# A change to a kernel

A Trainium2 kernel in raw Bass. Each change is traced through the code before it is run; then its result is given, and at the end why.

## The inputs

From the reference program:

~~~python
D_MODEL = 1024
BATCH = 1
SEQ = 256
DEPTH = 2
CHUNK = 64
N_META = 16
N_MIXERS = 2
EPS = 1e-6
GLA_HEADS = 4
GLA_KEY = D_MODEL // 2
GLA_DK = GLA_KEY // GLA_HEADS
GLA_DV = D_MODEL // GLA_HEADS
GLA_GATE_RANK = 16
GLA_TAU = 16.0
GLA_IN = 2 * GLA_KEY + 2 * D_MODEL
ATT_HEADS = 8
ATT_HEAD_DIM = D_MODEL // ATT_HEADS
KV_LATENT = 256
IDX_HEADS = 8
IDX_DIM = 64
TOPK_MAX = 256
Q_BLOCK = 128
DSA_IN = ATT_HEADS * ATT_HEAD_DIM + KV_LATENT + IDX_HEADS * IDX_DIM + IDX_DIM + IDX_HEADS
REL_BUCKETS = 32
REL_MAX_DIST = 128
D_FF = -(-(8 * D_MODEL) // (3 * 256)) * 256
N_GLA = (DEPTH + 1) // 2
N_DSA = DEPTH // 2
PAD = Q_BLOCK - N_META
N_A_LAYERS = DEPTH // 2
N_B_LAYERS = DEPTH - N_A_LAYERS
RMS_EPS = 1e-6
GN_EPS = 1e-5
ROPE_THETA = 10000.0
MASK_VALUE = -1e30
RET_HEADS = 4
RET_QK_DIM = D_MODEL // RET_HEADS
RET_V_DIM = 2 * D_MODEL // RET_HEADS
RET_IN = 2 * RET_HEADS * RET_QK_DIM + 2 * RET_HEADS * RET_V_DIM
MLA_HEADS = 8
MLA_NOPE = 128
MLA_ROPE = 64
def setup_inputs(seed=0):
    out = dict(first_inputs(seed))
    for name, value in second_inputs(seed + 1).items():
        if name != "x":
            out[name + "_2"] = value
    return out
def setup_inputs(seed=0):
    import zlib
    import numpy as np
    out = dict(_drawn_inputs(seed))
    spreads = {}
    factors = {'dsa_g_kv': 3.716,
     'norm_mix_g_2': 4.569,
     'norm_ffn_g_2': 4.986,
     'ret_gn_g_2': 8.0,
     'mla_norm_kv_g_2': 8.0,
     'mla_kv_a_norm_g_2': 8.0,
     'mla_q_a_norm_g_2': 8.0,
     'final_g_2': 2.783}
    for name, (base, spread) in spreads.items():
        noise = np.random.default_rng([zlib.crc32(name.encode()), seed]).standard_normal(out[name].shape)
        drawn = base * np.exp(spread * noise) if base else spread * noise
        out[name] = __import__('jax').numpy.asarray(drawn.astype(out[name].dtype))
    for name, factor in factors.items():
        out[name] = (out[name] * factor).astype(out[name].dtype)
    return out
~~~

## The kernel

This version passes the check below. Parts that the changes do not touch are left out, as marked.

~~~python
from contextlib import ExitStack
import numpy as np
import concourse.bass as bass
from concourse import mybir
F32 = mybir.dt.float32
F32R = mybir.dt.float32r
ALU = mybir.AluOpType
ACT = mybir.ActivationFunctionType
AX = mybir.AxisListType.X
P = 128
T = 272
NM = 16
TQ = 256
D = 1024
KC = 8
FF = 2816
FC = 22
WIN = (0, 16, 144)
NKEY = (144, 272)
# ... lines 20 to 25 stand in the diff
OUT_OF_REACH = -2.0e38
TAKEN = -3.0e38
NI = (272, 256, 128)
I0 = (0, 16, 144)
DOFF = (0, 272, 528)
DW = 656
C_ID, C_COSR, C_SINR, C_COSM, C_SINM, C_SCAN, C_END = 0, 128, 400, 672, 944, 1216, 1488
# ... lines 33 to 36 left out
    def activation(self, *a, **k):
        return lambda e: e.activation(*a, **k)
    def tensor_tensor(self, *a, **k):
        return lambda e: e.tensor_tensor(*a, **k)
    def tensor_scalar(self, *a, **k):
        return lambda e: e.tensor_scalar(*a, **k)
    def scalar_tensor_tensor(self, *a, **k):
        return lambda e: e.scalar_tensor_tensor(*a, **k)
    def tensor_copy(self, *a, **k):
        return lambda e: e.tensor_copy(*a, **k)
    def memset(self, *a, **k):
        return lambda e: e.memset(*a, **k)
    def reciprocal(self, *a, **k):
        return lambda e: e.reciprocal(*a, **k)
# ... lines 51 to 60 left out
    def transpose(self, *a, **k):
        return lambda e: e.transpose(*a, **k)
    def dma_start(self, *a, **k):
        return lambda e: e.dma_start(*a, **k)
NOTED = Noted()
class Lane:
    def __init__(self, sem):
        self.sem, self.ops, self.n, self.have = sem, [], 0, {}
    def wait(self, *toks):
        for t in toks:
# ... lines 71 to 75 left out
            sem, v = t
            if self.have.get(sem.name, 0) < v:
                self.have[sem.name] = v
                self.ops.append((None, sem, v))
    def do(self, fn, *toks):
        self.wait(*toks)
        self.n += 1
        self.ops.append((fn(NOTED), self.sem, 1))
        return (self.sem, self.n)
    def go(self, fn, *toks):
        self.wait(*toks)
        self.ops.append((fn(NOTED), None, 0))
    def dma(self, fn, sem, count, *toks):
        self.wait(*toks)
        self.ops.append((fn(NOTED), sem, 16))
        count[sem.name] = count.get(sem.name, 0) + 16
        return (sem, count[sem.name])
    def play(self, eng):
        for fn, sem, v in self.ops:
            if fn is None:
                eng.wait_ge(sem, v)
            elif sem is None:
                fn(eng)
            else:
                fn(eng).then_inc(sem, v)
class Ring:
    def __init__(self, bufs):
        self.bufs, self.free, self.idle = bufs, [None] * len(bufs), list(range(len(bufs)))
    def take(self):
        i = self.idle.pop(0)
        return i, self.bufs[i], self.free[i]
    def give(self, i, *toks):
        self.free[i] = list(toks)
        self.idle.append(i)
# ... lines 110 to 112 left out
    def add(self, gen):
        self.q.append(gen)
# ... lines 115 to 120 left out
    def until(self, cond):
        n = 0
        while not cond():
            n += 1
            assert self.q and n < 1000
            self.step()
# ... lines 127 to 131 left out
def when(cond):
    while not cond():
        yield
class X:
    def __init__(self, hi, lo, n):
        self.hi, self.lo, self.tok = hi, lo, [None] * n
def build(nc, A, out):
    ctx = ExitStack()
    with ctx:
        def sb(name, shape, dt=F32):
            return ctx.enter_context(nc.sbuf_tensor(name, shape, dt))
        def sem(name):
            return ctx.enter_context(nc.semaphore(name))
        h = sb("h", [P, KC, T])
        xh = sb("xh", [P, KC, T], F32R)
        xl = sb("xl", [P, KC, T], F32R)
# ... lines 148 to 168 stand in the diff
        pe, act, dve, pool = (Lane(sem(n)) for n in ("s_pe", "s_act", "s_dve", "s_pool"))
        sp = Lane(None)
        dcount = {}
        s_raw = [sem(f"s_raw{i}") for i in range(NRAW)]
        s_cst, s_tab, s_row, s_stage, s_bd, s_br, s_a2, s_out = (
            sem(n) for n in ("s_cst", "s_tab", "s_row", "s_stage", "s_bd", "s_br", "s_a2", "s_out"))
        s_xs = [sem(f"s_x{i}") for i in range(2)]
        s_dk = [sem(f"s_dk{i}") for i in range(2)]
        lin = Ring(psum[0:4])
        aux = Ring(psum[4:8])
        tr = Ring(tmp)
        rr = Ring(rst)
        sr = Ring(ssq)
        tasks = Tasks(6)
        ident = cst[:, C_ID:C_ID + P]
        gcol, off = {}, 0
# ... lines 185 to 187 left out
        def G(c):
            return gains[:, c:c + 1]
        class Arena:
            def __init__(self):
                self.at = 0
            def __call__(self, *shape):
                n = int(np.prod(shape))
                v = arena[:, self.at:self.at + n]
                self.at += n
                assert self.at <= NAR, self.at
                if len(shape) == 2:
                    v = v.rearrange("p (a b) -> p a b", a=shape[0])
                if len(shape) == 3:
                    v = v.rearrange("p (a b c) -> p a b c", a=shape[0], b=shape[1])
                return v
        def lasts():
            return [(q.sem, q.n) for q in (pe, act, dve, pool) if q.n]
        slabs = []
        def wslab(W, r0, kc, c0, cols=256):
# ... lines 207 to 312 left out
        class Unit:
            pass
        class Stream:
# ... lines 316 to 326 stand in the diff
                if s >= len(slabs):
                    return
                r = s % NRAW
                for view, src in slabs[s][0]:
# ... lines 331 to 409 stand in the diff
            return [t1, t2]
        h_tok = [None] * KC
        def gained(x, g, k, n0, free):
            t1 = act.do(lambda e: e.activation(x.hi[:, k, n0:T], h[:, k, n0:T], ACT.Copy, scale=G(g + k)),
                        h_tok[k], t_gain, free)
            t2 = dve.do(lambda e: e.scalar_tensor_tensor(
                x.lo[:, k, n0:T], h[:, k, n0:T], G(g + k), x.hi[:, k, n0:T].bitcast(F32),
                ALU.mult, ALU.subtract), h_tok[k], t_gain, t1, free)
            x.tok[k] = [t1, t2]
        sq_reader, sq_turn = [None, None], [0]
        class Squares:
# ... lines 421 to 435 stand in the diff
            def plain(self, srcs, toks):
                buf = self.buf[:, 0:self.n]
                self.last = pool.do(lambda e: e.tensor_tensor(buf, srcs[0], srcs[1], ALU.add), toks, self.free)
                for s in srcs[2:]:
                    self.last = pool.do(lambda e, s=s: e.tensor_tensor(buf, buf, s, ALU.add), self.last)
            def total(self):
                self.bank, self.ps, free = aux.take()
                ps, buf, n = self.ps, self.buf, self.n
                self.tok = pe.do(lambda e: e.matmul(ps[:, 0:n], ones[:, :], buf[:, 0:n], start=True, stop=True),
                                 self.last, free, t_const)
                sr.give(self.i, self.tok)
            def root(self, width, eps, dst, free):
                ps, n = self.ps, self.n
# ... lines 449 to 455 stand in the diff
                aux.give(self.bank, t)
                return t
        class Norm:
            def __init__(self, n0, xs=()):
                self.n0, self.xs = n0, xs
# ... lines 461 to 475 stand in the diff
            for k in range(u.n):
                pe.wait(x.tok[k0 + k])
                for m, (a, b) in enumerate(((u.hi, x.hi), (u.hi, x.lo), (u.lo, x.hi))):
# ... lines 479 to 488 left out
        def chunk(x, n0, n1, k0=0):
            u = W.next()
            i, ps, free = grab(lin)
            pe.wait(free)
            t = mm3(ps, u, x, n0, n1, k0, True, True)
            tasks.step()
            return i, ps, t
        def wide(x, n0, n1, parts, evac):
            for j in range(4):
                got = [grab(lin) for _ in range(2)]
                k0 = 0
                for p in range(parts):
                    for c, (i, ps, free) in enumerate(got):
                        u = W.next()
                        if p == 0:
                            pe.wait(free)
# ... lines 505 to 507 left out
                    k0 += u.n
        def add_h(n0, norm, was):
            def evac(j, i, ps, t):
# ... lines 511 to 517 stand in the diff
            i, ps, f = aux.take()
            pe.wait(tok, f)
            for w in range(3):
# ... lines 521 to 523 left out
            t2 = act.do(lambda e: e.activation(dst[:, 1:3, :], ps[:, P:3 * P].rearrange("p (a b) -> p a b", a=2),
# ... lines 525 to 527 left out
        xin = X(xh, xl, KC)
        x_free = [None]
        def ffn(norm, n0, after):
            n = T - n0
            y = X(ah, al, FC)
            y_free = lasts()
            for j in range(FC // 2):
                got = []
                for c in range(4):
# ... lines 537 to 542 stand in the diff
                    ia, ta, fa = grab(tr)
                    ib, tb, fb = grab(tr)
                    t = dve.do(lambda e: e.tensor_tensor(ta[:, 0:n], pg[:, 0:n], rbc[:, n0:T], ALU.mult),
# ... lines 546 to 548 left out
                    t1 = dve.do(lambda e: e.tensor_tensor(ta[:, 0:n], pu[:, 0:n], rbc[:, n0:T], ALU.mult), tu, t)
# ... lines 550 to 553 left out
            x_free[0] = (pe.sem, pe.n)
# ... lines 555 to 557 left out
        for k in range(KC):
            i, ps, free = aux.take()
            pe.wait(t_x, t_meta, t_id, free)
# ... lines 561 to 594 stand in the diff
        got = {}
        SEG = ((0, 0, NM), (1, 0, 64), (1, 64, 128), (2, 0, 64), (2, 64, 128))
        def gates():
            for c in range(4):
                yield from room(aux)
                i, ps, f = aux.take()
# ... lines 601 to 607 stand in the diff
            yield
            t = act.do(lambda e: e.activation(zb, za, ACT.Abs), t_zz)
            t = act.do(lambda e: e.activation(zb, zb, ACT.Exp, scale=-1.0), t)
            t = act.do(lambda e: e.activation(zb, zb, ACT.Ln, bias=one[:, :]), t)
            yield
            t = dve.do(lambda e: e.scalar_tensor_tensor(za, za, 0.0, zb, ALU.min, ALU.subtract), t)
            for c in range(4):
                t_cum = dve.do(lambda e: e.tensor_tensor_scan(
                    zb[:, c, :], cst[:, C_SCAN:C_SCAN + T], za[:, c, :], 0.0, ALU.mult, ALU.add), t, t_cst)
            yield
            dve.wait(t_cum)
            dve.do(lambda e: e.tensor_tensor(za[:, :, 0:NM], zb[:, :, 0:NM],
                                             zb[:, :, NM - 1:NM].broadcast_to([P, 4, NM]), ALU.subtract))
            for c in range(4):
                zc = zb[:, c, NM:T].rearrange("p (c n) -> p c n", n=64)
                t = dve.do(lambda e: e.tensor_tensor(
                    za[:, c, NM:T].rearrange("p (c n) -> p c n", n=64), zc, zc[:, :, 63:64].broadcast_to([P, 4, 64]),
                    ALU.subtract))
            yield
            t_e = act.do(lambda e: e.activation(za, za, ACT.Exp, scale=-1.0 / 16), t)
            act.do(lambda e: e.activation(et[:, :, 0:1], zb[:, :, NM - 1:NM], ACT.Exp, scale=1.0 / 16), t_cum)
            got["et"] = act.do(lambda e: e.activation(et[:, :, 1:5], zb[:, :, 79:T:64], ACT.Exp, scale=1.0 / 16))
            yield from when(lambda: t_k[3] is not None)
            t_kd = dve.do(lambda e: e.tensor_tensor(kf, kf, za, ALU.mult), t_e, t_k)
            yield
            for c in range(4):
                def put(t, t2, c=c):
# ... lines 635 to 641 stand in the diff
                i, ps, f = aux.take()
                t = pe.do(lambda e: e.matmul(
# ... lines 644 to 653 stand in the diff
                if g % 2:
                    yield
            yield from when(lambda: t_q[c] is not None)
            raw_O = []
            for v in range(2):
                yield from room(aux)
                i, ps, f = aux.take()
                pe.wait(f, t_q[c])
# ... lines 662 to 671 stand in the diff
                sq.add(O[:, 2 * c + v, :], raw_O[v])
            read = sq.last
            yield
            yield from room(aux)
            sq.total()
            yield from room(rr)
# ... lines 678 to 683 stand in the diff
            rr.give(j, t_O[2 * c + 1])
        def v_chunk(c, x, t_vt, vt, free, zero, scaled):
            i, ps, t = x
            j, tb, f = grab(tr)
            if scaled:
                t = dve.do(lambda e: e.tensor_tensor(tb[:, :], ps[:, 0:T], rbc[:, :], ALU.mult), t, f)
            else:
                t = act.do(lambda e: e.activation(tb[:, :], ps[:, 0:T], ACT.Copy), t, f)
            lin.give(i, t)
            def put(f, t):
# ... lines 694 to 702 stand in the diff
            v_chunk(c, chunk(xin, 0, T), t_vt, vt, None, t_zv, True)
        for c in range(4):
            tasks.add(gla_head(c))
        for c in range(4):
            i, ps, t = chunk(xin, 0, T)
# ... lines 708 to 738 stand in the diff
        ar = Arena()
        Ef = ar(2176)
        qi = Ef[:, 0:1024].rearrange("p (a b) -> p a b", a=4)
# ... lines 742 to 745 left out
        KT = ar(KC, T)
        vt = ar(3, D)
        acc = ar(2, T)
# ... lines 749 to 756 stand in the diff
        brow = KT.rearrange("p a b -> p (a b)")[0:8, 2 * T:4 * T]
        rb = KT[0:32, 4, 0:8]
        start = lasts()
# ... lines 760 to 762 left out
        t_zv = pool.do(lambda e: e.memset(vt[:, 0, :], 0.0), start)
        got = {}
# ... lines 765 to 781 left out
        def index_weights(t):
# ... lines 783 to 787 left out
            yield
            got["w8"] = dve.do(lambda e: e.tensor_copy(
                w8, ps[:, 0:256].rearrange("p (b n) -> p b n", b=2)[:, :, 120:128]), t)
# ... lines 791 to 802 stand in the diff
        lin.give(i, t_ki)
        cx = X(ah[:, 8:10, :], al[:, 8:10, :], 2)
        t_c = []
# ... lines 806 to 810 left out
        def normed(srcs, toks, n, width, g, x, n0, free):
            yield from room(sr)
            sq = Squares(n)
            for s, t in zip(srcs, toks):
                sq.add(s, t)
            read = sq.last
            yield
            yield
            yield from room(aux)
            sq.total()
            yield from room(rr)
# ... lines 822 to 833 stand in the diff
            c, m = hd // 2, hd % 2
            yield from when(lambda: "w8" in got and (hd == 0 or t_acc[1][hd - 1] is not None)
                            and len(aux.idle) >= 2 and len(tr.idle) >= 2)
# ... lines 837 to 885 left out
        t_K, t_vt = [None] * 8, [None] * 8
        def heads(u, evac):
            for g in range(4):
# ... lines 889 to 891 left out
                pe.wait(free)
# ... lines 893 to 904 left out
        def attend(hd, y, y_free, ready, logits, bias_of, scale, done):
# ... lines 906 to 963 left out
            pe.wait(f, t_t, t_vt[hd])
            for b in range(2):
                for w in range(b + 2):
                    t = pe.do(lambda e: e.matmul(ps[:, b * P:(b + 1) * P], vt[:, w, hd * P:(hd + 1) * P],
# ... lines 968 to 974 stand in the diff
            i, ps, t = chunk(xin, NM, T)
            tasks.until(lambda: qr_.idle)
            jq, q, f = qr_.take()
# ... lines 978 to 980 left out
            last = []
# ... lines 982 to 988 left out
        x_free[0] = (pe.sem, pe.n)
        tasks.drain()
        new = Norm(NM, [(xin, gcol["norm_ffn"] + 8, NM)])
        wide(y, NM, T, 1, add_h(NM, new, norm.read))
        norm = ffn(new, NM, lambda: Norm(NM))
        ar = Arena()
        start = lasts()
        cs, sn = ar(T), ar(T)
        kq = ar(16, T)
        vt = ar(3, 2 * D)
        dkr = Ring([ar(DW) for _ in range(2)])
        Sr = Ring([ar(DW) for _ in range(2)])
        stage = vt[:, 2, 0:D]
        t_pad = pool.do(lambda e: e.memset(stage, 0.0), start)
        t_stage = act.dma(lambda e: e.dma_start(stage[0:NM, :], A["meta_2"]), s_stage, dcount, t_pad)
        new = Norm(0, [(xin, gcol["norm_mix_g_2"], 0)])
        for k in range(KC):
            i, ps, f = aux.take()
            t = pe.do(lambda e, ps=ps, k=k: e.transpose(ps[:, 0:P], stage[:, k * P:(k + 1) * P], ident), t_stage, f)
            t = act.do(lambda e, ps=ps, k=k: e.activation(h[:, k, 0:NM], ps[:, 0:NM], ACT.Copy), t, h_tok[k])
# ... lines 1009 to 1014 stand in the diff
                norm.tok, h_tok[k], norm.read, stage_done)
            new.free = (dve.sem, dve.n)
            new.feed(k)
        norm = new
        t_zv = pool.do(lambda e: e.memset(vt[:, 0, :], 0.0), start)
        t_kq, t_vt, t_O = [None] * 8, [None] * 16, [None] * 16
        OC = [(2 * (v // 4) + v % 4) if v % 4 < 2 else (8 + 2 * (v // 4) + v % 4 - 2) for v in range(16)]
# ... lines 1022 to 1038 left out
        def ret_head(hd):
# ... lines 1040 to 1044 left out
            for w in range(3):
                yield from room(aux)
                i, ps, f = aux.take()
                pe.wait(f, t_kq[hd], t_kq[4 + hd])
# ... lines 1049 to 1059 left out
            for v in range(4):
# ... lines 1061 to 1063 left out
                pe.wait(f, t_s, t_vt[c])
# ... lines 1065 to 1089 left out
            sq = Squares(T)
            for v in range(4):
                sq.add(o[v], tt[v])
            read = sq.last
            yield
            yield
            yield from room(aux)
            sq.total()
            yield from room(rr)
# ... lines 1099 to 1104 stand in the diff
        for hd in range(4):
            for c in (hd, 4 + hd):
# ... lines 1107 to 1129 stand in the diff
        vt = ar(3, D)
        Ef = ar(4 * NE)
# ... lines 1132 to 1141 stand in the diff
        xk = X(ah[:, 0:8, :], al[:, 0:8, :], KC)
# ... lines 1143 to 1161 stand in the diff
            t = dve.do(lambda e, ps=ps, c=c: e.tensor_tensor(ck[:, c, :], ps[:, 0:T], rbc[:, :], ALU.mult), t, start)
            lin.give(i, t)
            t_c.append(t)
        tasks.add(normed([ck[:, c, :] for c in range(4)], t_c, T, 512.0, gcol["mla_kv_a_norm_g_2"], xc, 0, start))
        p1 = chunk(xk, 0, T)
        p2 = chunk(xk, 0, T)
        t_km = rope(p1, p2, 0, T, cs, sn, kr[:, 0, :], kr[:, 1, :], [got["cs"], start])
        for a in range(2):
            for g in range(4):
                t_km = pool.do(lambda e, a=a, g=g: e.tensor_copy(km[32 * g:32 * g + 32, 4 * a + g, :],
# ... lines 1172 to 1180 stand in the diff
            i, ps, t = chunk(xc, 0, T)
            t_K[hd] = act.do(lambda e, ps=ps, hd=hd: e.activation(KT[:, hd, :], ps[:, 0:T], ACT.Copy), t, start)
            lin.give(i, t_K[hd])
# ... lines 1184 to 1186 left out
        for a in range(2):
            p1 = chunk(xq, NM, T)
            p2 = chunk(xq, NM, T)
# ... lines 1190 to 1192 left out
        y_free = lasts()
        for hd in range(8):
# ... lines 1195 to 1200 left out
            def logits(b, ps, f, hd=hd, q=q, t=t, last=last):
# ... lines 1202 to 1204 left out
                pe.wait(f, t, t_K[hd], t_qr[a], t_km)
# ... lines 1206 to 1212 left out
        tasks.drain()
        new = Norm(NM, [(xin, gcol["norm_ffn_g_2"] + 8, NM)])
        wide(y, NM, T, 1, add_h(NM, new, norm.read))
        norm = ffn(new, NM, lambda: Norm(NM))
        ar = Arena()
# ... lines 1218 to 1223 stand in the diff
                h[:, k, NM:T], h[:, k, NM:T], G(gcol["final_g_2"] + k), rbc[:, NM:T], ALU.mult, ALU.mult),
                norm.tok, h_tok[k], norm.read))
        for half in range(2):
# ... lines 1227 to 1239 left out
        sp.wait(t_out)
# ... lines 1241 to 1282 left out
    chunk = np.where(np.arange(T) < NM, 0, 1 + (np.arange(T) - NM) // 64)
    size = (NM, P, P)
    for hd in range(4):
# ... lines 1286 to 1302 left out
    arrays, A = {}, {}
# ... lines 1304 to 1307 left out
        A[name] = nc.dram_tensor("in_" + name, a.shape, F32, kind="ExternalInput").ap()
# ... lines 1309 to 1312 left out
~~~

## The check

Each version is built for the chip and then run in the instruction-level simulator with its race detector on. The run must end, and the outputs must be finite and agree with the reference within bounds. A version can fail by a data race, a semaphore race, a deadlock, NaN or inf, wrong values, a read of memory that it has not written, or a refusal by the build. The simulator fills memory that was never written with NaN and refuses most reads of bytes that still belong to an earlier tile.

## Change 1, to the kernel above

~~~diff
--- before.py
+++ after.py
@@ -20,6 +20,7 @@
 MASKED = (80, 208)
 NRAW = 3
 NUNIT = 4
+NFIRST = 5
 AHEAD = 3
 LB = 544
 BIG = 1.0e30
@@ -148,21 +149,21 @@
         ah = sb("ah", [P, FC, T], F32R)
         al = sb("al", [P, FC, T], F32R)
         raw = [sb(f"raw{i}", [P, 2048]) for i in range(NRAW)]
-        uh = [sb(f"uh{i}", [P, 1024], F32R) for i in range(NUNIT)]
+        uh = [sb(f"uh{i}", [P, 1024], F32R) for i in range(NFIRST)]
         ul = [sb(f"ul{i}", [P, 1024], F32R) for i in range(NUNIT)]
         cst = sb("cst", [P, C_END])
         gains = sb("gains", [P, P])
-        grow = sb("grow", [P, P])
         ones = sb("ones", [P, P])
         eps6 = sb("eps6", [P, 1])
         eps5 = sb("eps5", [P, 1])
         one = sb("one", [P, 1])
+        spare = sb("spare", [P, 1])
         rbc = sb("rbc", [P, T])
         rst = [sb(f"rst{i}", [P, T]) for i in range(2)]
         ssq = [sb(f"ssq{i}", [P, T]) for i in range(3)]
         sqt = sb("sqt", [P, 2, T])
         tmp = [sb(f"tmp{i}", [P, T]) for i in range(6)]
-        NAR = 14672
+        NAR = 13772
         arena = sb("arena", [P, NAR])
         psum = [ctx.enter_context(nc.psum_tensor(f"ps{i}", [P, 512], F32)) for i in range(8)]
         biasd = nc.dram_tensor("bias_rows", (8, P * (LB + 1)), F32, kind="Internal").ap()
@@ -316,11 +317,10 @@
             def __init__(self):
                 self.units = [(s, j, len(u) == j + 1) for s, (_, u) in enumerate(slabs) for j in range(len(u))]
                 self.loaded = {}
-                self.made = []
+                self.first, self.made = [], []
                 self.taken = 0
-                self.slot_free = [None] * NUNIT
+                self.free = []
                 self.raw_free = [None] * NRAW
-                self.last_split = {}
                 for s in range(NRAW):
                     self.load(s)
             def load(self, s):
@@ -331,79 +331,116 @@
                     dst = view(raw[r])
                     self.loaded[s] = sp.dma(lambda e, d=dst, x=src: e.dma_start(d, x), s_raw[r], dcount,
                                             self.raw_free[r])
-            def split(self, i):
+            def split_first(self):
+                i = len(self.first)
                 s, j, last = self.units[i]
                 view, kc = slabs[s][1][j]
                 src = view(raw[s % NRAW])
-                slot = i % NUNIT
-                hi, lo = uh[slot], ul[slot]
-                free = self.slot_free[slot]
+                hi, lo = uh[i % NFIRST], ul[i % NUNIT]
+                free = self.free[i - NFIRST] if i >= NFIRST else None
                 u = Unit()
                 n = 8 if kc in ("pad", "twice", "four") else 6 if kc == "heads" else kc
                 u.hi = hi[:, 0:n * P].rearrange("p (k n) -> p k n", k=n)
                 u.lo = lo[:, 0:n * P].rearrange("p (k n) -> p k n", k=n)
-                u.n, u.slot = n, slot
-                pieces = [(src, lambda t: t)]
+                u.n, u.slot = n, i
+                u.pieces = [(src, lambda t: t)]
                 zero = None
                 if kc == "pad":
                     pool.do(lambda e, a=hi: e.memset(a[:, :].bitcast(F32), 0.0), free)
                     zero = pool.do(lambda e, a=lo: e.memset(a[:, :].bitcast(F32), 0.0))
-                    pieces = [(src, lambda t: t[:, :, 0:16])]
+                    u.pieces = [(src, lambda t: t[:, :, 0:16])]
                 if kc == "twice":
-                    pieces = [(src, lambda t, g=g: t[:, :, 64 * g:64 * g + 64]) for g in range(2)]
+                    u.pieces = [(src, lambda t, g=g: t[:, :, 64 * g:64 * g + 64]) for g in range(2)]
                 if kc == "four":
-                    pieces = [(src, lambda t, g=g: t[:, :, 32 * g:32 * g + 32]) for g in range(4)]
+                    u.pieces = [(src, lambda t, g=g: t[:, :, 32 * g:32 * g + 32]) for g in range(4)]
                 if kc == "heads":
-                    pieces = [(src[:, g], lambda t, g=g: t[:, :, 32 * g:32 * g + 32]) for g in range(4)]
-                for a, pick in pieces:
-                    t_hi = act.do(lambda e, o=pick(u.hi), a=a: e.activation(o, a, ACT.Copy),
-                                  self.loaded[s], free, zero)
+                    u.pieces = [(src[:, g], lambda t, g=g: t[:, :, 32 * g:32 * g + 32]) for g in range(4)]
+                u.free = [self.loaded[s], free, zero]
+                for a, pick in u.pieces:
+                    u.tok = act.do(lambda e, o=pick(u.hi), a=a: e.activation(o, a, ACT.Copy), u.free)
+                self.first.append(u)
+            def split_second(self):
+                i = len(self.made)
+                s, j, last = self.units[i]
+                u = self.first[i]
+                for a, pick in u.pieces:
                     t_lo = dve.do(lambda e, o=pick(u.lo), a=a, b=pick(u.hi).bitcast(F32):
-                                  e.tensor_tensor(o, a, b, ALU.subtract), self.loaded[s], free, zero, t_hi)
-                u.tok = [t_hi, t_lo]
+                                  e.tensor_tensor(o, a, b, ALU.subtract), u.free, u.tok,
+                                  self.free[i - NUNIT] if i >= NUNIT else None)
+                u.tok = [u.tok, t_lo]
                 if last:
-                    self.raw_free[s % NRAW] = [t_hi, t_lo]
+                    self.raw_free[s % NRAW] = u.tok
                     self.load(s + NRAW)
                 self.made.append(u)
+            def ahead(self, first, second):
+                while len(self.first) < min(first, len(self.units)):
+                    self.split_first()
+                while len(self.made) < min(second, len(self.units)):
+                    self.split_second()
             def next(self):
-                while len(self.made) < min(self.taken + AHEAD, len(self.units)):
-                    self.split(len(self.made))
+                self.ahead(self.taken + AHEAD + 1, self.taken + AHEAD)
                 u = self.made[self.taken]
                 self.taken += 1
                 return u
             def done(self, u, tok):
-                self.slot_free[u.slot] = [tok]
+                if u.slot == len(self.free):
+                    self.free.append(None)
+                self.free[u.slot] = tok
         dve.do(lambda e: e.memset(ones[:, :], 1.0))
         dve.do(lambda e: e.memset(eps6[:, :], 1e-6))
         dve.do(lambda e: e.memset(eps5[:, :], 1e-5))
         t_const = dve.do(lambda e: e.memset(one[:, :], 1.0))
+        act.do(lambda e: e.activation(spare[:, 0:1], one[:, :], ACT.Copy), t_const)
         ar = Arena()
-        stage = ar(3, D)
+        kf = ar(4, T)
+        qf = ar(4, T)
+        O = ar(KC, T)
+        stage = arena[:, 0:3 * D].rearrange("p (a b) -> p a b", a=3)
+        Sr = Ring([ar(5, 256) for _ in range(3)])
+        grow = ar(P)
+        et = ar(4, 5)
+        kdt = ar(3, 512)
+        vt = ar(3, D)
+        a2, ha = kdt[:, 0, :], kdt[:, 1, 0:T]
         t_pad = pool.do(lambda e: e.memset(stage[:, 0, :], 0.0))
         t_id = sp.dma(lambda e: e.dma_start(cst[:, 0:P], A["c_tab"][:, 0:P]), s_cst, dcount)
         t_x = []
         for b in range(2):
             t_x.append(sp.dma(lambda e, b=b: e.dma_start(stage[:, 1 + b, :], A["x"][0, b * P:(b + 1) * P, :]),
                               s_xs[b], dcount))
-        W = Stream()
+        s_row0 = sem("s_row0")
         r0 = 0
+        rows = []
         for name, n in ROWS:
             src = A[name]
             if len(src.shape) == 2:
                 src = src.rearrange("a (k n) -> (a k) n", n=P)
             else:
                 src = src.rearrange("(k n) -> k n", n=P)
-            t_row = act.dma(lambda e, r0=r0, n=n, s=src: e.dma_start(grow[r0:r0 + n, :], s), s_row, dcount)
-            if r0 == 0:
-                t_meta = act.dma(lambda e: e.dma_start(stage[0:NM, 0, :], A["meta"]), s_stage, dcount, t_pad)
+            rows.append((r0, n, src))
             r0 += n
         assert r0 == P
-        t_cst = act.dma(lambda e: e.dma_start(cst[:, P:C_END], A["c_tab"][:, P:C_END]), s_tab, dcount)
+        t_row0 = act.dma(lambda e: e.dma_start(grow[0:16, :], rows[0][2]), s_row0, dcount)
+        t_meta = act.dma(lambda e: e.dma_start(stage[0:NM, 0, :], A["meta"]), s_stage, dcount, t_pad)
+        W = Stream()
+        for r0, n, src in rows[1:]:
+            t_row = sp.dma(lambda e: e.dma_start(grow[r0:r0 + n, :], src), s_row, dcount)
+        t_cst = sp.dma(lambda e: e.dma_start(cst[:, P:C_END], A["c_tab"][:, P:C_END]), s_tab, dcount)
+        t_z2 = pool.do(lambda e: e.memset(a2, 0.0))
+        t_zv = pool.do(lambda e: e.memset(vt[:, 0, :], 0.0))
+        t_a2 = act.dma(lambda e: e.dma_start(a2[0:16, :], A["gla_w_a2"][0]), s_a2, dcount, t_z2)
         def grab(ring):
             tasks.until(lambda: ring.idle)
             return ring.take()
         def split_into(x, k, src, n0, n1, *toks):
             t1 = act.do(lambda e: e.activation(x.hi[:, k, n0:n1], src, ACT.Copy), *toks)
+            t2 = dve.do(lambda e: e.tensor_tensor(x.lo[:, k, n0:n1], src, x.hi[:, k, n0:n1].bitcast(F32),
+                                                  ALU.subtract), *toks, t1)
+            x.tok[k] = [t1, t2]
+            return [t1, t2]
+        def split_steps(x, k, src, n0, n1, *toks):
+            t1 = act.do(lambda e: e.activation(x.hi[:, k, n0:n1], src, ACT.Copy), *toks)
+            yield
             t2 = dve.do(lambda e: e.tensor_tensor(x.lo[:, k, n0:n1], src, x.hi[:, k, n0:n1].bitcast(F32),
                                                   ALU.subtract), *toks, t1)
             x.tok[k] = [t1, t2]
@@ -421,15 +458,16 @@
             def __init__(self, n):
                 self.i, self.buf, self.free = sr.take()
                 self.n, self.k, self.last, self.pending = n, 0, None, None
-            def add(self, src, tok):
+            def add(self, src, tok, by=None):
+                by = by or pool
                 buf, n = self.buf[:, 0:self.n], self.k
                 if n == 0:
-                    self.last = pool.do(lambda e: e.tensor_tensor(buf, src, src, ALU.mult), tok, self.free)
+                    self.last = by.do(lambda e: e.tensor_tensor(buf, src, src, ALU.mult), tok, self.free)
                 else:
                     i = sq_turn[0] % 2
                     sq_turn[0] += 1
                     sq = sqt[:, i, 0:self.n]
-                    t = pool.do(lambda e: e.tensor_tensor(sq, src, src, ALU.mult), tok, sq_reader[i])
+                    t = by.do(lambda e: e.tensor_tensor(sq, src, src, ALU.mult), tok, sq_reader[i])
                     self.last = pool.do(lambda e: e.tensor_tensor(buf, buf, sq, ALU.add), t, self.last)
                     sq_reader[i] = self.last
                 self.k += 1
@@ -449,7 +487,7 @@
                 t = act.do(lambda e: e.activation(dst, ps[:, 0:n], ACT.Sqrt, bias=eps[:, :], scale=1.0 / width),
                            self.tok, t_const, free)
                 aux.give(self.bank, t)
-                return dve.do(lambda e: e.reciprocal(dst, dst), t)
+                return t
             def mean(self, width, dst, free):
                 ps, n = self.ps, self.n
                 t = act.do(lambda e: e.activation(dst, ps[:, 0:n], ACT.Copy, scale=1.0 / width), self.tok, free)
@@ -461,15 +499,18 @@
                 self.sq = Squares(T - n0)
                 self.free = (dve.sem, dve.n) if dve.n else None
                 self.tok = None
-            def feed(self, k):
+            def feed(self, k, by=None):
                 for x, g, n0 in self.xs:
                     gained(x, g, k, n0, x_free[0])
-                self.sq.add(h[:, k, self.n0:T], h_tok[k])
+                self.sq.add(h[:, k, self.n0:T], h_tok[k], by)
                 self.read = self.sq.last
             def root(self):
                 tasks.until(lambda: aux.idle)
                 self.sq.total()
-                self.tok = self.sq.root(float(D), eps6, rbc[:, self.n0:T], self.free)
+                self.rms = self.sq.root(float(D), eps6, rbc[:, self.n0:T], self.free)
+            def ready(self):
+                dst = rbc[:, self.n0:T]
+                self.tok = dve.do(lambda e: e.reciprocal(dst, dst), self.rms)
         def mm3(ps, u, x, n0, n1, k0, first, last):
             n = n1 - n0
             pe.wait(u.tok)
@@ -511,7 +552,7 @@
                 h_tok[j] = dve.do(lambda e: e.tensor_tensor(h[:, j, n0:T], h[:, j, n0:T], ps[:, 0:T - n0], ALU.add),
                                   t, was)
                 lin.give(i, h_tok[j])
-                norm.feed(j)
+                norm.feed(j, dve if j >= 6 else None)
             return evac
         def to_tokens(src, tok, dst, free, zero, put):
             yield from room(aux)
@@ -537,6 +578,8 @@
                     got.append(chunk(xin, n0, T))
                     if j == 0 and c == 0:
                         norm.root()
+                    if j == 0 and c == 1:
+                        norm.ready()
                 for c in range(2):
                     (ig, pg, tg), (iu, pu, tu) = got[c], got[c + 2]
                     f = 2 * j + c
@@ -561,34 +604,31 @@
             for b in (1, 2, 0):
                 t = pe.do(lambda e, ps=ps, b=b, k=k: e.transpose(
                     ps[:, b * P:(b + 1) * P], stage[:, b, k * P:(k + 1) * P], ident))
-            dve.do(lambda e, ps=ps, k=k: e.tensor_copy(h[:, k, 0:NM], ps[:, 0:NM]), t)
-            h_tok[k] = dve.do(lambda e, ps=ps, k=k: e.tensor_copy(h[:, k, NM:T], ps[:, P:3 * P]))
+            if k % 2:
+                act.do(lambda e, ps=ps, k=k: e.activation(h[:, k, 0:NM], ps[:, 0:NM], ACT.Copy), t)
+                h_tok[k] = act.do(lambda e, ps=ps, k=k: e.activation(h[:, k, NM:T], ps[:, P:3 * P], ACT.Copy))
+            else:
+                dve.do(lambda e, ps=ps, k=k: e.tensor_copy(h[:, k, 0:NM], ps[:, 0:NM]), t)
+                h_tok[k] = dve.do(lambda e, ps=ps, k=k: e.tensor_copy(h[:, k, NM:T], ps[:, P:3 * P]))
             aux.give(i, h_tok[k])
+        stage_done = list(h_tok)
         i, ps, free = aux.take()
-        t = pe.do(lambda e, ps=ps: e.transpose(ps[:, 0:P], grow[:, :], ident), t_row, t_id, free)
-        t_gain = dve.do(lambda e, ps=ps: e.tensor_copy(gains[:, :], ps[:, 0:P]), t)
+        t = pe.do(lambda e, ps=ps: e.transpose(ps[:, 0:16], grow[0:16, :], ident[0:16, 0:16]), t_row0, t_id, free)
+        t_gain = dve.do(lambda e, ps=ps: e.tensor_copy(gains[:, 0:16], ps[:, 0:16]), t)
         aux.give(i, t_gain)
+        W.ahead(1, 1)
         norm = Norm(0, [(xin, gcol["norm_mix"], 0)])
         for k in range(KC):
-            norm.feed(k)
-        ar = Arena()
-        stage_done = [h_tok[KC - 1]]
-        kf = ar(4, T)
-        qf = ar(4, T)
-        O = ar(KC, T)
+            norm.feed(k, dve)
         za, zb = O[:, 0:4, :], O[:, 4:8, :]
-        kdt = ar(3, 512)
-        vt = ar(3, D)
-        S = ar(20, 256)
-        et = ar(4, 5)
-        a2, ha = kdt[:, 0, :], kdt[:, 1, 0:T]
-        t_z2 = pool.do(lambda e: e.memset(a2, 0.0), stage_done)
-        t_zv = pool.do(lambda e: e.memset(vt[:, 0, :], 0.0), stage_done)
-        t_a2 = act.dma(lambda e: e.dma_start(a2[0:16, :], A["gla_w_a2"][0]), s_a2, dcount, t_z2)
-        i, ps, t = chunk(xin, 0, T)
+        first = chunk(xin, 0, T)
         norm.root()
-        t_ha = dve.do(lambda e, ps=ps: e.tensor_tensor(ha, ps[:, 0:T], rbc[:, :], ALU.mult), t, norm.tok, stage_done)
-        lin.give(i, t_ha)
+        def gate_input():
+            i, ps, t = first
+            norm.ready()
+            t = dve.do(lambda e: e.tensor_tensor(ha, ps[:, 0:T], rbc[:, :], ALU.mult), t, norm.tok, stage_done)
+            lin.give(i, t)
+            return t
         t_k, t_vt, t_q, t_kt = [None] * 4, [None] * 8, [None] * 4, [None] * 4
         t_S = [[None] * 5 for _ in range(4)]
         t_O = [None] * 8
@@ -601,7 +641,7 @@
                 t = pe.do(lambda e: e.matmul(ps[:, 0:T], a2[:, c * P:(c + 1) * P], ha, start=True, stop=True),
                           t_a2, t_ha, f)
                 t_zz = dve.do(lambda e: e.tensor_scalar(za[:, c, :], ps[:, 0:T], G(gcol["gla_b_a"] + c), None,
-                                                        ALU.add), t)
+                                                        ALU.add), t, t_gain)
                 aux.give(i, t_zz)
                 if c == 1:
                     yield
@@ -635,7 +675,8 @@
                     t_kt[c] = t2
                 yield from to_tokens(kf[:, c, :], t_kd, kdt[:, :, c * P:(c + 1) * P], None, None, put)
         def gla_head(c):
-            yield from when(lambda: t_kt[c] is not None and t_vt[2 * c + 1] is not None)
+            yield from when(lambda: t_kt[c] is not None and t_vt[2 * c + 1] is not None and Sr.idle)
+            js, S, fs = Sr.take()
             for g in range(5):
                 yield from room(aux)
                 w, a, b = SEG[g]
@@ -644,10 +685,10 @@
                     ps[:, 0:256], kdt[a:b, w, c * P:(c + 1) * P], vt[a:b, w, 256 * c:256 * c + 256],
                     start=True, stop=True), t_kt[c], t_vt[2 * c + 1], f)
                 if g == 0:
-                    t = dve.do(lambda e: e.tensor_copy(S[:, 5 * c, :], ps[:, 0:256]), t)
+                    t = dve.do(lambda e: e.tensor_copy(S[:, 0, :], ps[:, 0:256]), t, fs)
                 else:
                     t = dve.do(lambda e: e.scalar_tensor_tensor(
-                        S[:, 5 * c + g, :], S[:, 5 * c + g - 1, :], et[:, c, g:g + 1], ps[:, 0:256],
+                        S[:, g, :], S[:, g - 1, :], et[:, c, g:g + 1], ps[:, 0:256],
                         ALU.mult, ALU.add), t, got["et"], t_S[c][g - 1])
                 aux.give(i, t)
                 t_S[c][g] = t
@@ -662,10 +703,11 @@
                 for g in range(5):
                     n0, n1 = (0, NM) if g == 0 else (NM + 64 * (g - 1), NM + 64 * g)
                     t = pe.do(lambda e: e.matmul(
-                        ps[:, n0:n1], S[:, 5 * c + g, v * P:(v + 1) * P], qf[:, c, n0:n1], start=True, stop=True),
+                        ps[:, n0:n1], S[:, g, v * P:(v + 1) * P], qf[:, c, n0:n1], start=True, stop=True),
                         t_S[c][g])
                 raw_O.append(act.do(lambda e: e.activation(O[:, 2 * c + v, :], ps[:, 0:T], ACT.Copy), t))
                 aux.give(i, raw_O[v])
+            Sr.give(js, t)
             yield from room(sr)
             sq = Squares(T)
             for v in range(2):
@@ -678,6 +720,8 @@
             yield
             j, r, f = rr.take()
             t = sq.root(256.0, eps6, r[:, :], f)
+            yield
+            t = dve.do(lambda e: e.reciprocal(r[:, :], r[:, :]), t)
             for v in range(2):
                 t_O[2 * c + v] = dve.do(lambda e: e.tensor_tensor(O[:, 2 * c + v, :], O[:, 2 * c + v, :], r[:, :], ALU.mult),
                                         t, read)
@@ -694,9 +738,15 @@
                 tr.give(j, f)
                 t_vt[c] = t
             tasks.add(to_tokens(tb, t, vt[:, :, c * P:(c + 1) * P], free, zero, put))
-        tasks.add(gates())
         for c in range(4):
             i, ps, t = chunk(xin, 0, T)
+            if c == 0:
+                t_ha = gate_input()
+                j, ps2, f = aux.take()
+                t_gain = pe.do(lambda e: e.transpose(ps2[:, 0:P], grow[:, :], ident), t_row, f)
+                t_gain = dve.do(lambda e: e.tensor_copy(gains[:, 16:P], ps2[:, 16:P]), t_gain)
+                aux.give(j, t_gain)
+                tasks.add(gates())
             t_k[c] = dve.do(lambda e, ps=ps, c=c: e.tensor_tensor(kf[:, c, :], ps[:, 0:T], rbc[:, :], ALU.mult), t)
             lin.give(i, t_k[c])
         for c in range(8):
@@ -708,31 +758,31 @@
             t_q[c] = dve.do(lambda e, ps=ps, c=c: e.scalar_tensor_tensor(
                 qf[:, c, :], ps[:, 0:T], 128.0 ** -0.5, rbc[:, :], ALU.mult, ALU.mult), t)
             lin.give(i, t_q[c])
-        def gate_out(y, nchunk, at, t_O, g):
+        def gate_out(y, nchunk, at, t_O, g, kept):
             y_free = lasts()
-            held = []
-            def finish():
-                c, i, ps, t = held.pop(0)
-                tasks.until(lambda: t_O[c] is not None)
+            def merge(c, jg, tg, t_g):
+                yield from when(lambda: t_O[c] is not None)
+                o = at(c)
+                t = dve.do(lambda e: e.scalar_tensor_tensor(o, o, G(g + c), tg, ALU.mult, ALU.mult), t_g, t_O[c])
+                kept.give(jg, t)
+                yield
+                yield from split_steps(y, c, o, 0, T, t, y_free)
+            for c in range(nchunk):
+                i, ps, t = chunk(xin, 0, T)
                 ia, ta, fa = grab(tr)
-                ib, tb, fb = grab(tr)
                 t = dve.do(lambda e: e.tensor_tensor(ta[:, :], ps[:, 0:T], rbc[:, :], ALU.mult), t, fa)
                 lin.give(i, t)
-                t = act.do(lambda e: e.activation(tb[:, :], ta[:, :], ACT.Silu), t, fb)
-                t = dve.do(lambda e: e.scalar_tensor_tensor(ta[:, :], at(c), G(g + c), tb[:, :], ALU.mult, ALU.mult),
-                           t, t_O[c])
-                tr.give(ib, t)
-                tr.give(ia, *split_into(y, c, ta[:, :], 0, T, t, y_free))
-            for c in range(nchunk):
-                held.append((c,) + chunk(xin, 0, T))
-                if len(held) == 4 or t_O[held[0][0]] is not None:
-                    finish()
-            while held:
-                finish()
+                jg, tg, fg = grab(kept)
+                t = act.do(lambda e: e.activation(tg, ta[:, :], ACT.Silu), t, fg)
+                tr.give(ia, t)
+                tasks.add(merge(c, jg, tg, t))
             tasks.drain()
             x_free[0] = (pe.sem, pe.n)
         y = X(ah, al, KC)
-        gate_out(y, KC, lambda c: O[:, c, :], t_O, gcol["gla_g_out"])
+        kept = Ring([kf[:, c, :] for c in range(4)] + [ar(T) for _ in range(2)])
+        tasks.until(lambda: t_kt[3] is not None)
+        kept.free[0:4] = [t_kt] * 4
+        gate_out(y, KC, lambda c: O[:, c, :], t_O, gcol["gla_g_out"], kept)
         new = Norm(0, [(xin, gcol["norm_ffn"], 0)])
         wide(y, 0, T, 1, add_h(0, new, norm.read))
         norm = ffn(new, 0, lambda: Norm(0, [(xin, gcol["norm_mix"] + 8, 0)]))
@@ -749,8 +799,8 @@
         best = ar(2, 8)
         w8 = ar(2, 8)
         bias = [ar(KC, n) for n in NKEY]
-        pr = Ring([ar(5, P) for _ in range(3)])
-        qr_ = Ring([ar(TQ) for _ in range(4)])
+        pr = Ring([ar(5, P) for _ in range(2)])
+        qr_ = Ring([ar(TQ) for _ in range(3)])
         stat = ar(4, 16)
         wT = bias[1][:, 0, 0:TQ]
         hot = KT[0:32, 0:2, :]
@@ -791,12 +841,14 @@
             aux.give(i, got["w8"])
         i, ps, t = chunk(xin, 0, T)
         norm.root()
+        second = chunk(xin, 0, T)
+        norm.ready()
         t = dve.do(lambda e, ps=ps: e.scalar_tensor_tensor(wT, ps[:, NM:T], 8.0 ** -0.5, rbc[:, NM:T], ALU.mult, ALU.mult),
                    t, norm.tok, start)
         lin.give(i, t)
         tasks.add(index_weights(t))
         tasks.add(bias_rows())
-        i, ps, t = chunk(xin, 0, T)
+        i, ps, t = second
         for m in range(2):
             t_ki = dve.do(lambda e, ps=ps, m=m: e.tensor_tensor(
                 kim[64 * m:64 * m + 64, m, :], ps[64 * m:64 * m + 64, 0:T], rbc[64 * m:64 * m + 64, :], ALU.mult), t, t_zk)
@@ -822,12 +874,18 @@
             yield
             j, r, f = rr.take()
             t_r = sq.root(width, eps6, r[:, 0:n], f)
-            for k, s in enumerate(srcs):
-                t = dve.do(lambda e: e.scalar_tensor_tensor(s, s, G(g + k), r[:, 0:n], ALU.mult, ALU.mult), t_r, read)
-                split_into(x, k, s, n0, n0 + n, t, free)
-                if k % 2:
-                    yield
-            rr.give(j, t)
+            yield
+            t_r = dve.do(lambda e: e.reciprocal(r[:, 0:n], r[:, 0:n]), t_r)
+            ts = [dve.do(lambda e: e.scalar_tensor_tensor(s, s, G(g + k), r[:, 0:n], ALU.mult, ALU.mult), t_r, read)
+                  for k, s in enumerate(srcs)]
+            rr.give(j, ts[-1])
+            yield
+            parts = [split_steps(x, k, s, n0, n0 + n, ts[k], free) for k, s in enumerate(srcs)]
+            for p in parts:
+                next(p)
+            yield
+            for p in parts:
+                yield from p
         tasks.add(normed([cf[:, 0, :], cf[:, 1, :]], t_c, T, 256.0, gcol["dsa_g_kv"], cx, 0, start))
         t_acc = [[None] * 8 for _ in range(2)]
         def index_head(hd, t_qi):
@@ -968,7 +1026,8 @@
                                                  pt[:, 2 * b + w, :], start=(w == 0), stop=(w == b + 1)))
             pr.give(jp, t)
             yield
-            aux.give(i, *split_into(y, hd, ps[:, 0:TQ], NM, T, t, y_free))
+            toks = yield from split_steps(y, hd, ps[:, 0:TQ], NM, T, t, y_free)
+            aux.give(i, *toks)
         y = X(ah, al, KC)
         y_free = lasts()
         for c in range(KC):
@@ -1009,6 +1068,7 @@
             aux.give(i, t)
         stage_done = t
         norm.root()
+        norm.ready()
         for k in range(KC):
             h_tok[k] = dve.do(lambda e, k=k: e.scalar_tensor_tensor(
                 h[:, k, NM:T], h[:, k, NM:T], G(gcol["norm_final"] + k), rbc[:, NM:T], ALU.mult, ALU.mult),
@@ -1099,6 +1159,8 @@
             yield
             j, r, f = rr.take()
             t = sq.root(512.0, eps5, r[:, :], f)
+            yield
+            t = dve.do(lambda e: e.reciprocal(r[:, :], r[:, :]), t)
             for v in range(4):
                 t_O[4 * hd + v] = dve.do(lambda e: e.tensor_tensor(o[v], o[v], r[:, :], ALU.mult), t, read)
             rr.give(j, t_O[4 * hd + 3])
@@ -1107,23 +1169,27 @@
                 p1 = chunk(xin, 0, T)
                 if c == 0:
                     norm.root()
+                p2 = chunk(xin, 0, T)
+                if c == 0:
+                    norm.ready()
                     dve.do(lambda e: e.tensor_tensor(cs, cst[:, C_COSR:C_COSR + T], rbc[:, :], ALU.mult),
                            norm.tok, start, t_cst)
                     t_cs = dve.do(lambda e: e.tensor_tensor(sn, cst[:, C_SINR:C_SINR + T], rbc[:, :], ALU.mult))
-                p2 = chunk(xin, 0, T)
                 t_kq[c] = rope(p1, p2, 0, T, cs, sn, kq[:, 2 * c, :], kq[:, 2 * c + 1, :], [t_cs, start])
             for c in range(4 * hd, 4 * hd + 4):
                 v_chunk(c, chunk(xin, 0, T), t_vt, vt, stage_done, t_zv, True)
             tasks.until(lambda: dkr.idle)
             tasks.add(ret_head(hd))
         y = X(ah, al, 16)
-        gate_out(y, 16, lambda c: kq[:, OC[c], :], t_O, gcol["ret_gn_g_2"])
+        kept = Ring([cs, sn])
+        kept.free = [t_kq] * 2
+        gate_out(y, 16, lambda c: kq[:, OC[c], :], t_O, gcol["ret_gn_g_2"], kept)
         new = Norm(0, [(xin, gcol["norm_ffn_g_2"], 0)])
         wide(y, 0, T, 2, add_h(0, new, norm.read))
         norm = ffn(new, 0, lambda: Norm(0, [(xin, gcol["norm_mix_g_2"] + 8, NM)]))
         ar = Arena()
         start = lasts()
-        qr_ = Ring([ar(TQ) for _ in range(4)])
+        qr_ = Ring([ar(TQ) for _ in range(3)])
         qr = ar(4, TQ)
         KT = ar(KC, T)
         km = ar(8, T)
@@ -1132,10 +1198,11 @@
         er = Ring([Ef[:, NE * j:NE * (j + 1)] for j in range(4)])
         ck = Ef[:, 0:4 * T].rearrange("p (a b) -> p a b", a=4)
         cs, sn = Ef[:, 4 * T:5 * T], Ef[:, 5 * T:6 * T]
-        pt = ar(15, P)
-        pr = Ring([pt[:, 5 * j:5 * j + 5, :] for j in range(3)])
+        pt = ar(10, P)
+        pr = Ring([pt[:, 5 * j:5 * j + 5, :] for j in range(2)])
         kr = pt.rearrange("p a b -> p (a b)")[:, 0:2 * T].rearrange("p (a b) -> p a b", a=2)
-        cq = ar(6, TQ)
+        cqs = ar(6, TQ)
+        cq = [cqs[:, c, :] for c in range(6)]
         stat = ar(4, 16)
         t_zm = pool.do(lambda e: e.memset(km, 0.0), start)
         t_zv = pool.do(lambda e: e.memset(vt[:, 0, :], 0.0))
@@ -1143,19 +1210,21 @@
         xc = X(ah[:, 8:12, :], al[:, 8:12, :], 4)
         xq = X(ah[:, 12:18, :], al[:, 12:18, :], 6)
         t_cq = []
-        def q_chunk():
-            i, ps, t = chunk(xin, NM, T)
-            if not t_cq:
-                norm.root()
-                dve.do(lambda e: e.tensor_tensor(cs, cst[:, C_COSM:C_COSM + T], rbc[:, :], ALU.mult), norm.tok, start)
-                got["cs"] = dve.do(lambda e: e.tensor_tensor(sn, cst[:, C_SINM:C_SINM + T], rbc[:, :], ALU.mult))
-                for k in range(KC):
-                    gained(xk, gcol["mla_norm_kv_g_2"], k, 0, start)
-            t = dve.do(lambda e: e.tensor_tensor(cq[:, len(t_cq), :], ps[:, 0:TQ], rbc[:, NM:T], ALU.mult), t, start)
-            lin.give(i, t)
-            t_cq.append(t)
-        for c in range(2):
-            q_chunk()
+        def q_evac(x):
+            i, ps, t = x
+            c = len(t_cq)
+            t_cq.append(dve.do(lambda e: e.tensor_tensor(cq[c], ps[:, 0:TQ], rbc[:, NM:T], ALU.mult), t, norm.tok, start))
+            lin.give(i, t_cq[c])
+        p1 = chunk(xin, NM, T)
+        norm.root()
+        p2 = chunk(xin, NM, T)
+        norm.ready()
+        for k in range(KC):
+            gained(xk, gcol["mla_norm_kv_g_2"], k, 0, start)
+        q_evac(p1)
+        q_evac(p2)
+        dve.do(lambda e: e.tensor_tensor(cs, cst[:, C_COSM:C_COSM + T], rbc[:, :], ALU.mult), norm.tok, start)
+        got["cs"] = dve.do(lambda e: e.tensor_tensor(sn, cst[:, C_SINM:C_SINM + T], rbc[:, :], ALU.mult))
         t_c = []
         for c in range(4):
             i, ps, t = chunk(xk, 0, T)
@@ -1172,9 +1241,9 @@
                                                                  kr[32 * g:32 * g + 32, a, :]), t_km, t_zm)
         pool.wait(t_km)
         for c in range(4):
-            q_chunk()
+            q_evac(chunk(xin, NM, T))
         x_free[0] = (pe.sem, pe.n)
-        tasks.add(normed([cq[:, c, :] for c in range(6)], t_cq, TQ, 768.0, gcol["mla_q_a_norm_g_2"], xq, NM, start))
+        tasks.add(normed(cq, t_cq, TQ, 768.0, gcol["mla_q_a_norm_g_2"], xq, NM, start))
         tasks.until(lambda: xc.tok[3] is not None)
         t_K, t_vt = [None] * 8, [None] * 8
         for hd in range(8):
@@ -1218,6 +1287,7 @@
         start = lasts()
         res = ar(2, D)
         norm.root()
+        norm.ready()
         t_h = []
         for k in range(KC):
             t_h.append(dve.do(lambda e, k=k: e.scalar_tensor_tensor(
~~~

### Trace

1. The hunks in order.
- Constants and buffers: `uh` grows to `NFIRST = 5`, `ul` stays at 4. `grow` moves into the arena, `spare` is new, and `NAR` falls from 14672 to 13772.
- `Stream`: the split is cut into `split_first` (ACT, hi) and `split_second` (DVE, lo). Freedom is kept per unit index in `self.free`.
- Start: a new arena layout, `s_row0`, the other rows and the table moved to SP, and a spare activation.
- `Squares.add` gains `by`. `root` no longer inverts; `Norm.ready` does.
- The stage copies alternate between ACT and DVE, and the gains are transposed in two parts.
- GLA states live in a ring `Sr` of 3. `gate_out` becomes `merge` tasks with a ring `kept`.
- `normed`, `attend` and the heads get extra yields. `pr` goes 3 to 2 and `qr_` 4 to 3.
- MLA: `q_evac` replaces `q_chunk`.

2. SBUF space, per partition in bytes.
- h, xh, xl 26112; ah, al 47872; raw 24576; uh 20480; ul 16384; cst 5952; gains and ones 1024.
- rbc 1088; rst 2176; ssq 3264; sqt 2176; tmp 6528; arena 55088.
- These sum to 212720. Four [P,1] columns add 16, or 128 if each is padded to 32.
- The Trainium skill gives about 208 KiB usable, which is 212992. It fits, narrowly.

3. Arena use.
- GLA: kf 1088, qf 2176, O 4352, Sr 8192, grow 8320, et 8340, kdt 9876, vt 12948, and the two extra `kept` slots reach 13492.
- Retention: 544 + 4352 + 6144 + 1312 + 1312 = 13664.
- MLA without `Ef`: 768+1024+2176+2176+3072+1280+1536+64 = 12096, leaving 1676 for 4·NE. NE is in a line left out; `cs, sn` need at least 1632.
- DSA: printed parts are 2176+2176+3072+544+16+16+3328+1280+768+64 = 13440, with four lines left out.
- Both shrink by 640 + 256 = 896 while NAR shrinks by 900. The 4-column difference matters only if the old use lay within 4 of 14672. The old total of step 2 also nearly filled SBUF, so 14672 need not be the exact use. This stays a small open risk.

4. Stream indices. `next` with taken = t brings `first` to index t+3 and `made` to t+2.
- t = 0: units 0..3 and 0..2. t = 2: unit 5 hi reads `free[0]`, unit 4 lo reads `free[0]`. In general both need `free[t-2]`.
- Units are taken and used in order in `chunk` and `wide`, so `done` appends in order. The `done` calls themselves are in lines left out.
- Can ACT overwrite `uh[i%5]` while DVE still reads the hi of unit i-5 for its lo? The PE token in `free[i-5]` comes after `pe.wait(u.tok)`, and `u.tok = [u.tok, t_lo]`. Closed.

5. The pad unit memsets `lo` waiting only on `free[i - NFIRST]`, although `ul` has 4 slots. Is unit i-4 still being read? That needs a pad unit with i ≥ 4. Pad picks `t[:, :, 0:16]`, the rank-16 gate, consumed by the very first `chunk`; that is unit 0, with no earlier occupant. The only other small projection shown (`w8`, columns 120:128) is not of that form, and there is one GLA layer. Closed on that reading of the slab list, which is left out.

6. Raw reload. `load(s + NRAW)` comes after `split_second` of the slab's last unit and waits for both its tokens. The Trainium skill states that ACT and DVE queues are strict FIFO, so earlier units of the slab are covered. `split_first` leads by one unit, hence at most one slab, and three are loaded. Closed.

7. Start-up overlay. `stage` is arena 0:3072, over kf, qf and part of O.
- kf is first written by `t_k[0]` on DVE, after `gate_input` made DVE wait on `stage_done = list(h_tok)`. Those tokens follow every PE transpose of stage.
- za and qf are written by DVE later still. a2, vt and grow lie above 8192, outside stage.
- The a2 memset precedes its DMA by `t_z2`. Closed.

8. Gains. `grow[0:16]` is loaded under `s_row0`; the transpose is [16,128] with a 16×16 identity into `ps[:, 0:16]`, legal shapes.
- The first norm reads columns 0..7 under the first `t_gain`, provided norm_mix leads ROWS (left out).
- Columns 16 on are written after `t_row`, whose value is the total over all row DMAs on `s_row`, so the shared semaphore is waited at its full count. PE has already waited `t_row0`.
- `gates` reads `gla_b_a` with `t_gain` added, and is queued after that token exists. Closed.

9. Squares with `by=dve`. DVE writes `sqt[i]` after `sq_reader[i]`; the Pool add waits for `t` and `self.last`. Each `sq_reader` is the Pool add that consumed the previous write, so mixing engines at j = 6 stays ordered. `norm.read` is the last add and covers all squares transitively.

10. `root` and `ready`. Is any `norm.tok` used while None, or rbc read uninverted?
- GLA: `ready` in `gate_input` before `t_k[0]`; ffn: at c = 1, before evacuation; DSA, retention and MLA: after the second chunk, before any rbc read; norm_final and the end: immediately.
- ACT's write of rbc waits `self.free`, the DVE count at Norm creation, which for the retention norm is replaced through `new.free` after each norm_final multiply. In MLA `gained` runs after `ready` and needs only h. Closed.

11. GLA ring. `S[:, 0, :]` waits `fs`, the PE token of the previous owner's last matmul, and later writes are on the same DVE queue. `when(... and Sr.idle)` is followed directly by `take`. Closed.

12. `gate_out`. kf slots wait on all `t_kt`, whose copies follow the transposes that read kf; `until(t_kt[3])` fills the list in order.
- Retention reuses cs, sn behind all of `t_kq`, the tokens on which PE relies for rope's results.
- `merge` rewrites `o` in place after `t_O[c]`; that op waited `read`, the squares' reads. The kept slot returns with the DVE token. Heads are queued before merges, so merges waiting for `t_O` do not precede their producers. Closed.

13. `rr` is now held across a yield, and the room test is also followed by a yield before `rr.take()`. Could three heads pop two slots in one round?
- GLA heads pass `t_q[c]` one chunk, hence one step, apart, or are spaced by `to_tokens`, run one after another in `gates`. Three in the same round needs both spacings to vanish.
- Retention heads are eight chunk pairs or more apart in issue and limited by `dkr`. `normed` has at most two live. No failing round is visible; the scheduler's lines are left out.

14. Step 13 misstates the retention spacing: each head follows 4 `chunk` calls for q and k plus 4 for v, so 8 steps. The conclusion stands.

15. Split generators. In `normed`, `next(p)` emits the hi copies and `yield from p` the lo parts; `rr.give(j, ts[-1])` follows the last read of `r`. In `attend` the bank returns with both tokens. Every lane wait names a token already emitted, so no run-time cycle can form. With `pr` at 2 and three query slots there is not a new kind of hold. MLA's `kr` takes 544 of the 1280 columns of `pt` and is read before `t_km`, which the logits wait for.

16. Weighing. No certain fault was found. The riskiest new access is ACT writing `uh[i%5]` one unit earlier, closed by `free[i - NFIRST]` with PE's wait on `u.tok`. The remaining risks are the arena's unseen sizes, the unseen slab list and the round timing of `rr`. The forecast is a pass.

Verdict before the run: it passes the check (chance of passing: 81 in 100).

### Result

The version was refused by the build.

~~~text
AssertionError: ran out of SBUF while allocating tensor arena (dt.float32[128, 13772]); need 55088B, have 55072B (base=174272, top=229344)
  line 1380, in kernel: build(nc, A, out)
  line 167, in build: arena = sb("arena", [P, NAR])
  line 143, in sb: return ctx.enter_context(nc.sbuf_tensor(name, shape, dt))
~~~

## Trying a fix

The message says `arena` needs 55088 B and has 55072 (base 174272, top 229344): 13772 columns asked, 13768 available. The fifth `uh` buffer adds 4096 B, moving `grow` returns 512 B, and `spare` is new. Taking these back puts the earlier base at 170688 less `spare`. The earlier 14672 columns, 58688 B, fitted below the same top, so `spare` costs at least 32 B, not 4 or 16. `NAR = 13772` therefore overshoots by 16 B, and step 2's sum missed this. A repair must free 16 B. Cutting `NAR` to 13768 rests on sizes in left-out lines: DSA and MLA shrink by 896, so their safe bound is 13776. Dropping `spare` supplies that bound, while the activation can write a column of `rbc`, still unused then.

~~~diff
--- before.py
+++ after.py
@@ -158,5 +158,4 @@
         eps5 = sb("eps5", [P, 1])
         one = sb("one", [P, 1])
-        spare = sb("spare", [P, 1])
         rbc = sb("rbc", [P, T])
         rst = [sb(f"rst{i}", [P, T]) for i in range(2)]
@@ -164,5 +163,5 @@
         sqt = sb("sqt", [P, 2, T])
         tmp = [sb(f"tmp{i}", [P, T]) for i in range(6)]
-        NAR = 13772
+        NAR = 13776
         arena = sb("arena", [P, NAR])
         psum = [ctx.enter_context(nc.psum_tensor(f"ps{i}", [P, 512], F32)) for i in range(8)]
@@ -391,5 +390,5 @@
         dve.do(lambda e: e.memset(eps5[:, :], 1e-5))
         t_const = dve.do(lambda e: e.memset(one[:, :], 1.0))
-        act.do(lambda e: e.activation(spare[:, 0:1], one[:, :], ACT.Copy), t_const)
+        act.do(lambda e: e.activation(rbc[:, 0:1], one[:, :], ACT.Copy), t_const)
         ar = Arena()
         kf = ar(4, T)
~~~

Without `spare` at least 55104 B remain, exactly 13776 columns, and that covers every arena layout that fitted 14672 before. The early write to `rbc` precedes `h_tok[7]` on ACT; DVE squares, Pool add, PE total and the ACT root follow by tokens, so the overwrite is ordered. The margin may be zero bytes. The build stopped before any execution, so a fault in `rr`, `merge` or the streams may still show. Chance of passing: 82 in 100.

The patched version passed the check.

The run confirms that the build fits `NAR = 13776` and that the version runs correctly; it was not run on a chip. The patch cures the fault and gives up the separate `spare` buffer, not its activation. "that covers every arena layout that fitted 14672 before" is too wide: GLA is laid out anew and retention did not shrink, but step 3 counts them at 13492 and 13664.

## Why change 1 failed

The deciding rule is the allocator's, shown by the message: a tensor must end at or below `top`, whatever the sum of its data says. The 16 KiB reserve that the Trainium skill gives comes off the partition as well, and one-column tensors take more than their four bytes. By the message's numbers, the old arena with `spare` in front of it would have ended at 170688 + 58688 = 229376, 32 bytes above `top`; it fitted only because `spare` did not exist. The patched build bears this out.

On a chip. The build refuses this version, so no program exists and nothing reaches a chip.

The trace in hindsight. Step 2 went wrong. Its sum of 212720 without columns is correct, but "It fits, narrowly" rested on a ceiling of 212992, taken from the skill's "about 208 KiB", an approximate figure. The margin left, 144 bytes with padded columns, was smaller than that figure's precision.

The printed code allowed a sharper test. The passing kernel's same buffers sum to 212736 with three columns; the new ones sum to 212720 with four. Hence the change saves 16 bytes and adds a column, and a padded column makes a kernel already near the ceiling larger. Step 16 did not list this among its remaining risks.

Step 3 leans on "the old total of step 2", but step 2 adds up only the new version. Step 3's worry about the arena's 4-column difference is removed rather than tested: the patched version's 13776 is 896 below the old 14672, exactly what the DSA and MLA arenas shrink by. Step 13's "eight chunk pairs" was wrong and step 14 corrected it.

To carry over. When a change trades buffers in an SBUF that is already nearly full, add up both versions in bytes with each small tensor at its padded size, and compare the net growth with the passing total. Do not close on a rounded capacity such as 208 KiB when the margin is only a few hundred bytes.
